# A change to a kernel

A Trainium2 kernel in raw Bass. Each change is traced through the code before it is run; then its result is given, and at the end why.

## The inputs

From the reference program:

~~~python
D_MODEL = 1024
BATCH = 1
SEQ = 1024
DEPTH = 1
DEC_BATCH = 8
DEC_SEQ = 1
PAST_LEN = 1024
PAGE_SIZE = 128
N_ADA = 6
EPS = 1e-6
NEG_INF = -1e30
ROPE_THETA = 500000.0
MLA_HEADS = 8
Q_LORA = 256
KV_LORA = 128
QK_NOPE = 64
QK_ROPE = 32
QK_DIM = QK_NOPE + QK_ROPE
V_HEAD = 64
LAT_DIM = KV_LORA + QK_ROPE
Q_BLOCK = 128
DIL_GROUPS = ((128, 1), (512, 4), (2048, 16))
N_DIL_GROUPS = 3
DIL_HEADS = 4
DIL_HEAD_DIM = 128
ROT_DIM = DIL_HEAD_DIM // 4
PEER_HEADS = 8
N_KEYS = 128
N_EXPERTS = N_KEYS * N_KEYS
PK_DIM = 256
PK_HALF = PK_DIM // 2
PEER_TOPK = 16
PEER_BLOCK = 256
O_KVL = Q_LORA
O_KR = O_KVL + KV_LORA
O_DIL = O_KR + QK_ROPE
O_GATE = O_DIL + 3 * N_DIL_GROUPS * DIL_HEADS * DIL_HEAD_DIM
IN_COLS = O_GATE + 2 * D_MODEL
MLA_OUT = MLA_HEADS * V_HEAD
DIL_OUT = DIL_HEADS * DIL_HEAD_DIM
kernel_name = 'hybrid_mla_dilated_peer_step'
~~~

The reference program's inputs, by name, type and shape:

~~~text
x_prompt: float32 [1, 1024, 1024]
x_sample: float32 [8, 1, 1024]
c_prompt: float32 [1, 1024]
c_sample: float32 [8, 1024]
cache_latent: float32 [1, 80, 128, 160]
state_dil0: float32 [1, 8, 128, 2, 4, 128]
state_dil1: float32 [1, 8, 512, 2, 4, 128]
state_dil2: float32 [1, 8, 1024, 2, 4, 128]
page_table: int32 [8, 8]
norm_mix_g: float32 [1, 1024]
norm_ffn_g: float32 [1, 1024]
w_ada: float32 [1, 1024, 6144]
b_ada: float32 [1, 6144]
w_in: float32 [1, 1024, 7072]
g_q_lora: float32 [1, 256]
g_kv_lora: float32 [1, 128]
w_uq: float32 [1, 256, 8, 96]
w_uk: float32 [1, 128, 8, 64]
w_uv: float32 [1, 128, 8, 64]
g_mla_qn: float32 [1, 96]
g_mla_kn: float32 [1, 96]
g_dil_qn: float32 [1, 128]
g_dil_kn: float32 [1, 128]
w_branch_mla: float32 [1, 512, 1024]
w_branch_dil: float32 [1, 512, 1024]
w_out: float32 [1, 1024, 1024]
w_pq: float32 [1, 1024, 2048]
sub_keys: float32 [1, 8, 2, 128, 128]
expert_u: float32 [1, 16384, 1024]
expert_v: float32 [1, 16384, 1024]
~~~

## The kernel

This version passes the check below. Parts that the changes do not touch are left out, as marked.

~~~python
from contextlib import ExitStack
import concourse.bass as bass
import math
import numpy as np
from concourse import mybir
F32 = mybir.dt.float32
F32R = mybir.dt.float32r
I32 = mybir.dt.int32
U32 = mybir.dt.uint32
BF16 = mybir.dt.bfloat16
ACT = mybir.ActivationFunctionType
ALU = mybir.AluOpType
AX = mybir.AxisListType
P = 128
D = 1024
KD = D // P
NPR = 1024
NSA = 8
# ... lines 19 to 22 left out
TILES = [(t * P, P) for t in range(NPR // P)] + [(NPR, NSA)]
# ... lines 24 to 31 left out
NG, DH, DE = 3, 4, 128
GW = DH * DE
RH = 16
PAGE, NPAGE, PAST = 128, 8, 1024
PH, NK, TOPK = 8, 128, 16
# ... lines 37 to 83 left out
def setup(nc, c, ctx, IN, OUT):
# ... lines 85 to 89 left out
    c.psum = ctx.enter_context(nc.psum_tensor("banks", [P, 8, 512], F32))
# ... lines 91 to 98 left out
    c.dram = {}
    def scratch(name, shape):
        c.dram[name] = nc.dram_tensor(name, shape, F32, kind="Internal").ap()
# ... lines 102 to 107 left out
    c.dram["tail_pick"] = nc.dram_tensor("tail_pick", (NSA, PH * TOPK), U32, kind="Internal").ap()
# ... lines 109 to 126 left out
        ins = pe.matmul(bank[:, 0:CH], c.ones[:, :], sq[:, k, :], start=(k == 0), stop=(k == n - 1))
# ... lines 128 to 137 left out
def stage_ada_and_norm(c):
# ... lines 139 to 141 left out
    with ExitStack() as ctx:
# ... lines 143 to 160 left out
        with nc.Block() as block:
            @block.sync
            def _(sp):
# ... lines 164 to 170 left out
                for dst, src in ((c.w_kv, "w_kv"), (c.w_uq, "w_uq"), (c.w_uk, "w_uk"), (c.w_uv, "w_uv")):
                    sp.dma_start(dst[:], IN[src]).then_inc(c.mla_in, 16)
                for dst, src in ((c.w_ukT, "w_ukT"), (c.own_key, "diag"), (c.table, "page_table")):
                    sp.dma_start(dst[:], IN[src]).then_inc(c.mla_sample_in, 16)
# ... lines 175 to 179 left out
            def _(act):
                for dst, src in ((bT, "b_adaT"), (c.gT, "gainsT"), (c.rows, "row_gains"), (c.ident, "ident"),
                                 (c.rot, "rot"), (c.masks, "masks"), (c.iota, "iota")):
                    act.dma_start(dst[:], IN[src]).then_inc(small_in, 16)
# ... lines 184 to 192 left out
                for i in range(NCH):
                    act.activation(root[:, i * CH:(i + 1) * CH], c.ps[1 + i][:, 0:CH], ACT.Sqrt,
                                   scale=1.0 / D, bias=c.eps[:]).then_inc(s["root"], 1)
# ... lines 196 to 263 left out
    ins = dve.tensor_tensor(out[:, :, RH:2 * RH], t[2], t[3], ALU.add)
# ... lines 265 to 268 left out
def stage_mla_project(c):
    nc, IN, OUT = c.nc, c.IN, c.OUT
    HB = MH // 2
    NT = len(TILES)
    with ExitStack() as ctx:
# ... lines 274 to 301 left out
        with nc.Block() as block:
            @block.sync
            def _(sp):
                for t, (t0, n) in enumerate(TILES):
                    sp.wait_ge(s["lat"], t + 1)
                    dst = OUT["latent_prompt"][t0:t0 + n] if n == P else OUT["latent_sample"]
                    sp.dma_start(dst, lat[t % 4][0:n, :]).then_inc(lat_out[t % 4], 16)
                for i in range(4):
                    sp.wait_ge(lat_out[i], 16 * ((NT + 3 - i) // 4))
            @block.tensor
            def _(pe):
# ... lines 313 to 326 left out
                def project(t):
                    t0, n = TILES[t]
# ... lines 329 to 382 left out
            def _(act):
# ... lines 384 to 411 left out
                def turned(t, mm, dst, done):
                    t0, n = TILES[t]
# ... lines 414 to 418 left out
                def turned_q(t):
                    t0, n = TILES[t]
                    turned(t, s["qT_mm"], c.QT[:, :, t0:t0 + n] if n == P else c.QTs, s["qT_copy"])
                def turned_k(t):
                    t0, n = TILES[t]
# ... lines 424 to 465 left out
            def _(dve):
# ... lines 467 to 516 left out
                dve.wait_ge(s["lat"], NT)
                dve.tensor_copy(c.lat_s[:], lat[(NT - 1) % 4][0:NSA, :])
def stage_attention(c, name, heads, width, QT, KT, V, span, finish, normed):
    nc = c.nc
    NT = NPR // P
    units = [(b, h) for b in range(NT) for h in range(heads)]
    U = len(units)
    HW = heads * width
# ... lines 525 to 530 left out
    with ExitStack() as ctx:
# ... lines 532 to 536 left out
        s = {t: c.sem(f"{name}_{t}") for t in "mm nmax exp turn copy pv out tile".split()}
        S = [c.ps[0:2], c.ps[2:4]]
        PT = c.ps[4:6]
        O = c.ps[6]
# ... lines 541 to 550 left out
        def values(pe, u):
# ... lines 552 to 559 left out
            ins.then_inc(s["pv"], 1)
        with nc.Block() as block:
# ... lines 562 to 586 left out
            def _(act):
                def exps(u):
# ... lines 589 to 595 left out
                    for j in range(0, w, 512):
                        n = min(512, w - j)
                        acc = ot[:, HW + heads + h:HW + heads + h + 1] if j == 0 else rs[:, 2 + u % 2:3 + u % 2]
                        ins = act.activation(prob[u % 2][:, j:j + n], S[u % 2][j // 512][:, 0:n], ACT.Exp,
                                             bias=ot[:, HW + h:HW + h + 1], accum_out=acc)
                    if w > 512:
                        c.astep(act, ins)
                        acc = ot[:, HW + heads + h:HW + heads + h + 1]
# ... lines 604 to 606 left out
                for u, (b, h) in enumerate(units):
                    if u + 1 < U:
                        exps(u + 1)
                    for i, (v, j0, n) in enumerate(turns):
                        if v == u:
                            act.wait_ge(s["turn"], i + 1)
                            if u >= 2:
                                act.wait_ge(s["pv"], u - 1)
# ... lines 615 to 622 left out
            def _(dve):
                def maxima(u):
# ... lines 625 to 627 left out
                    if h == 0 and b >= 2:
                        dve.wait_ge(finish.used, finish.per_tile * (b - 1))
                    bank = S[u % 2][m0 // 4]
                    at = (m0 % 4) * P
# ... lines 632 to 643 left out
                def outputs(u):
                    b, h = units[u]
                    ot = o[b % 2]
                    dst = ot[:, h * width:(h + 1) * width]
# ... lines 648 to 650 left out
                    if normed:
                        c.vstep(dve, dve.reciprocal(sm, sm))
                        dve.wait_ge(s["pv"], u + 1)
                        ins = dve.tensor_scalar(dst, src, sm, None, ALU.mult)
                    else:
                        dve.wait_ge(s["pv"], u + 1)
# ... lines 657 to 686 left out
class TurnOutput(Finish):
    per_tile = 1
    def __init__(self, c, dst):
        self.c, self.dst = c, dst
        self.used, self.copied = c.sem("mo_turned"), c.sem("mo_copied")
    def tensor(self, pe, b, o, s):
# ... lines 693 to 697 left out
        ins.then_inc(self.used, 1)
    def scalar(self, act, b, o, s):
        act.wait_ge(self.used, b + 1)
# ... lines 701 to 710 left out
def stage_mla_sample(c):
    nc, IN = c.nc, c.IN
    R = MH * NSA
# ... lines 714 to 717 left out
    with ExitStack() as ctx:
# ... lines 719 to 744 left out
        S = c.ps[6:8]
# ... lines 746 to 930 left out
def stage_dilated_project(c, g, w, wh, wl, sb, keys):
    nc, IN, OUT = c.nc, c.IN, c.OUT
    NB = len(TILES)
    if True:
# ... lines 935 to 945 left out
        def z_stores(v):
            ch, b = units[v]
            if b == NB - 1:
                dst = c.dram["q_dil_sample"][g].rearrange("(b f) -> b f", f=GW) if ch == 0 \
# ... lines 950 to 970 left out
        with nc.Block() as block:
# ... lines 972 to 978 left out
            def _(sp):
                for v in range(n_norm):
# ... lines 981 to 983 left out
                    for rows, dst in lots:
                        sp.dma_start(dst, z[v % 3][rows].rearrange("p h d -> p (h d)")).then_inc(k_out[v % 3], 16)
# ... lines 986 to 990 left out
                for b in range(NB):
# ... lines 992 to 994 left out
                    for rows, dst in lots:
                        src = c.dV[rows, b, :] if b < NB - 1 else c.dvs[:, g, :]
                        sp.dma_start(dst, src).then_inc(s["v_out"], 16)
# ... lines 998 to 1031 left out
            def _(act):
                def turned(v):
# ... lines 1034 to 1036 left out
                    if b == NB - 1:
                        dst = (c.dqs, c.dks)[ch][:, g]
                    else:
                        dst = (c.dQ, c.dK)[ch][:, :, b * P:(b + 1) * P]
# ... lines 1041 to 1043 left out
                for v, (ch, b) in enumerate(units):
# ... lines 1045 to 1049 left out
                    if ch == 2:
                        dst = c.dV[:, b, :] if b < NB - 1 else c.dvs[:, g, :]
                        act.activation(dst, src, ACT.Copy).then_inc(s["vcopy"], 1)
# ... lines 1053 to 1091 left out
class StoreOutput(Finish):
    def __init__(self, c, g, w):
        self.c, self.g = c, g
        self.used = c.sem(f"da{g}_stored")
# ... lines 1096 to 1129 left out
    def sync(self, sp, o, s):
        for b in range(NPR // P):
            sp.wait_ge(s["out"], DH * (b + 1))
            sp.dma_start(self.c.dram["o_group"][self.g][sub_slice(self.g, b)], o[b % 2][:]).then_inc(self.used, 16)
        sp.wait_ge(self.used, self.per_tile * (NPR // P))
class StoreAndScore(StoreOutput):
# ... lines 1136 to 1141 left out
        part = lambda i: room[:, i * 2 * GW:(i + 1) * 2 * GW].rearrange("p (b f) -> p b f", f=GW)
        self.key, self.query = [part(i) for i in range(2)], [part(2 + i) for i in range(2)]
    def load(self, sp, i):
# ... lines 1145 to 1149 left out
        sp.dma_start(self.query[i % 2], q.unsqueeze(0).to_broadcast([n, 2, GW])).then_inc(self.pair_in[i % 2], 16)
    def after_output(self, dve, u, o, att):
        c = self.c
        i, part = divmod(u, 4)
# ... lines 1154 to 1163 left out
    def sync(self, sp, o, s):
        self.load(sp, 0)
        self.load(sp, 1)
        for b in range(NPR // P):
            sp.wait_ge(s["out"], DH * (b + 1))
            sp.dma_start(self.c.dram["o_group"][self.g][sub_slice(self.g, b)], o[b % 2][:]).then_inc(self.used, 16)
# ... lines 1170 to 1172 left out
        sp.wait_ge(self.used, self.per_tile * (NPR // P))
class LastKeys:
# ... lines 1175 to 1177 left out
    def load_last(self, sp, room):
        g, n, step = NG - 1, P // 2, GROUPS[NG - 1][1]
        for i, landed in enumerate(self.landed):
            state = self.c.IN[f"state{g}"][2 * i:2 * i + 2, 0:step * (n - 1) + 1:step, 0:GW]
            for k in range(2):
                at = slice(k * n, (k + 1) * n)
                q = self.c.dram["q_dil_sample"][g, (2 * i + k) * GW:(2 * i + k + 1) * GW]
                sp.dma_start(room[at, 2 * i], state[k]).then_inc(landed, 16)
                sp.dma_start(room[at, 2 * i + 1], q.unsqueeze(0).to_broadcast([n, GW])).then_inc(landed, 16)
    def score_last(self, dve, i, room):
# ... lines 1188 to 1191 left out
        for k in range(2):
            at = slice(k * n, (k + 1) * n)
            ins = dve.tensor_reduce(c.scoresT[at, g, :, 2 * i + k], q[at].rearrange("p (h e) -> p h e", e=DE), AX.X, ALU.add)
        c.vstep(dve, ins)
class Combine(Finish):
# ... lines 1197 to 1208 stand in the diff
        at = 0
        flat = self.w[1][:].rearrange("p k n -> p (k n)")
        def take(*shape):
            nonlocal at
            n, at = math.prod(shape), at + math.prod(shape)
            return flat[:, at - n:at]
        self.x = [take(2, GW).rearrange("p (g n) -> p g n", n=GW) for i in range(2)]
        last = take(2, GW)
        self.ors = last.rearrange("p (g n) -> p g n", n=GW)
        self.qz = last[:, 0:NG * DH * (R + NSA)].rearrange("p (g n) -> p g n", g=NG)
        self.pT = take(NG, NSA, self.M).rearrange("p (g b m) -> p g b m", g=NG, m=self.M)
        self.stats = take(2, NT, 2 * DH).rearrange("p (g t h) -> p g t h", g=2, h=2 * DH)
# ... lines 1221 to 1226 left out
        self.m = sb("m", [P, NT, DH])
# ... lines 1228 to 1235 left out
        self.O, self.N4 = [c.ps[1], c.ps[3]], c.ps[5]
# ... lines 1237 to 1247 left out
    def gpsimd(self, pool, s):
# ... lines 1249 to 1259 left out
        for n in range(NSA // 2):
            pool.wait_ge(s["pv"], DH * (n + 1))
# ... lines 1262 to 1264 left out
    def after_maxima(self, dve, u, o, att):
# ... lines 1266 to 1275 left out
        dve.tensor_tensor(e[:, 0:2], self.least.unsqueeze(1).to_broadcast([P, 2, DH]), self.stats[:, :, b, 0:DH], ALU.subtract)
        dve.tensor_tensor(e[:, 2], self.least, nm, ALU.subtract).then_inc(s["diff"], 1)
    def after_output(self, dve, u, o, att):
        b, h = divmod(u, DH)
        c, s, R = self.c, self.s, self.R
        if u == 0:
            c.vstep(dve, dve.memset(self.qz, 0.0))
# ... lines 1283 to 1289 stand in the diff
            dve.wait_ge(s["exp"], b + 1)
            dve.tensor_tensor(den[:, 0:2], e[:, 0:2], self.stats[:, :, b, DH:], ALU.mult)
            c.vstep(dve, dve.tensor_tensor(den[:, 2], e[:, 2], o[b % 2][:, GW + DH:GW + 2 * DH], ALU.mult))
            c.vstep(dve, dve.tensor_reduce(self.sum, self.den, AX.X, ALU.add))
            c.vstep(dve, dve.reciprocal(self.inv, self.sum))
            dve.tensor_tensor(e, e, self.inv.unsqueeze(1).to_broadcast([P, NG, DH]), ALU.mult).then_inc(s["weights"], 1)
        if u == 5:
# ... lines 1297 to 1299 left out
            c.vstep(dve, dve.tensor_tensor(
                self.sc[:, :, P:], self.N1[0:R, 0:NG * NSA].rearrange("p (g k) -> p g k", k=NSA),
# ... lines 1302 to 1307 stand in the diff
            dve.tensor_scalar(self.sc[:], self.sc[:], self.st[0:R, 2:3], None, ALU.mult).then_inc(s["norm"], 1)
    def begin(self, dve):
# ... lines 1310 to 1321 left out
                c.vstep(dve, ins)
        ins.then_inc(s["y"], 1)
# ... lines 1324 to 1331 stand in the diff
        s, x = self.s, self.x[b % 2]
        act.wait_ge(self.x_in[b % 2], 16 * (b // 2 + 1))
        act.wait_ge(s["weights"], b + 1)
# ... lines 1335 to 1343 left out
    def after_copy(self, act, u):
        b, h = divmod(u, DH)
        s, R = self.s, self.R
# ... lines 1347 to 1353 stand in the diff
        if u == 10:
# ... lines 1355 to 1360 stand in the diff
            for g in range(NG):
                act.activation(self.pT[:, g, :, 0:DH].rearrange("p b h -> p h b"),
# ... lines 1363 to 1365 left out
    def scalar(self, act, b, o, s):
        if b < self.NT - 1:
            return
# ... lines 1369 to 1376 stand in the diff
            for g in range(NG):
                pe.transpose(self.N0[0:R, g * P:(g + 1) * P], c.scoresT[:, g].rearrange("p h b -> p (h b)"), c.ident[:, :])
# ... lines 1379 to 1391 left out
        if 19 <= u < 19 + NG * NSA // 2:
            if u == 19:
                pe.wait_ge(s["ptc"], 1)
            for n in (2 * (u - 19), 2 * (u - 19) + 1):
# ... lines 1396 to 1398 left out
                ins = pe.matmul(self.O[b // 4][b % 4 * M:(b % 4 + 1) * M, :].rearrange("p (h e) -> p h e", e=DE),
                                self.pT[:, g, b, :],
                                self.V[g][b] if g == 1 else
                                self.V[g][b if g == 0 else b // 2].rearrange("p (h e) -> p h e", e=DE),
                                start=(g == 0), stop=(g == NG - 1))
# ... lines 1404 to 1418 stand in the diff
            for g in range(NG):
                pe.matmul(out, c.dvs[:, g, h * DE:(h + 1) * DE], self.pTn[:, g, h * NSA:(h + 1) * NSA],
                          start=(g == 0), stop=False)
            if h == 0:
                pe.wait_ge(t["o_rows"], 2)
            for i in range(2):
                ins = pe.matmul(out[:, 4 * i:4 * i + 4], self.ors[:, i, h * DE:(h + 1) * DE], picked[:, h],
                                start=False, stop=(i == 1))
        ins.then_inc(t["out"], 1)
def stage_mix(c):
    nc, IN = c.nc, c.IN
    KO, HP, G, NE = GW // P, 2 * PH, 2, EARLY * P
# ... lines 1431 to 1435 left out
    NB, RB = MIX_BATCHES, 2
# ... lines 1437 to 1439 left out
    with ExitStack() as ctx:
# ... lines 1441 to 1443 left out
        w2, wl2 = zip(*(same_place(c, ctx, [P, D], [(f"mx_w{i}", F32), (f"mx_w_low{i}", F32R)]) for i in range(2)))
        wh2 = [sb(f"w_high{i}", [P, D], F32R) for i in range(2)]
        ringR, ring = same_place(c, ctx, [P, RB * G, 2 * D], [("mx_rows_high", F32R), ("mx_rows", F32)])
        w = [flat(t[:]) for t in w2] + [flat(ring[:, i, 0:D]) for i in range(2)]
# ... lines 1448 to 1461 left out
        acc, h_row = c.acc0, c.o_mlaT[:, :, 0:NE]
        s = {n: c.sem("mx_" + n) for n in ("w_hi w_lo mm sig y y_hi y_lo out_mm out stored sq sum root inv xn h2 "
# ... lines 1464 to 1475 left out
        Q, S = c.ps[6], c.ps[7]
# ... lines 1477 to 1502 left out
        with nc.Block() as block:
            @block.sync
            def _(sp):
# ... lines 1506 to 1513 left out
                def branch(n):
                    if n >= 2:
                        sp.wait_ge(s["mm"], branch_freed(n - 2))
                    for dst, src in ((wb[n % 2][:, 0:KO], IN["w_mla"][n % KD]), (wb[n % 2][:, KO:], IN["w_dilb"][n % KD])):
                        sp.dma_start(dst, src).then_inc(wb_in[n % 2], 16)
# ... lines 1519 to 1525 left out
                def keep(p):
                    for m in range(KD):
                        sp.wait_ge(s["out"], m + 1 if p == 0 else O1 + 2 * (m + 1))
                        sp.dma_start(c.dram["x1_dram"][:, m, own(p)], x[:, m, own(p)]).then_inc(s["stored"], 16)
# ... lines 1530 to 1566 left out
            def _(pool):
                pool.wait_ge(s["half_tile"], 1)
                for b in range(NB):
                    for j in range(G):
# ... lines 1571 to 1573 left out
                        at = c.expert0[:, b * G + j:b * G + j + 1]
# ... lines 1575 to 1578 left out
            def _(pe):
# ... lines 1580 to 1644 left out
                for u in range(S1, len(SUBS)):
                    gated(u)
                    if u == S1 + ROUTER_AT:
                        pe.wait_ge(s["keys_in"], 16)
                        pe.wait_ge(s["h2"], KD)
# ... lines 1650 to 1664 left out
            def _(act):
# ... lines 1666 to 1681 left out
                def roots(p):
                    act.wait_ge(s["sum"], (p + 1) * KD)
                    n0 = PASSES[p][0][0]
                    for n, (c0, c1) in enumerate(PASSES[p]):
                        act.activation(sq_at(p, 2)[:, c0 - n0:c1 - n0], c.ps[n][:, 0:c1 - c0], ACT.Sqrt,
                                       scale=1.0 / D, bias=c.eps[:]).then_inc(s["root"], 1)
                def modulate(p, cols):
                    act.wait_ge(s["stored"], 16 * KD * (p + 1))
                    for k in range(KD):
                        act.wait_ge(s["xn"], p * KD + k + 1)
                        act.activation(x[:, k, cols], c.x_normed[:, k, cols], ACT.Identity, scale=gs[:, k, 0:1],
                                       bias=sh[:, k, 0:1]).then_inc(s["h2"], 1)
# ... lines 1694 to 1698 left out
                def copied_scores(n):
# ... lines 1700 to 1702 left out
                    act.activation(sc, S[:, 0:NE].rearrange("p (t k) -> p t k", k=NK), ACT.Copy).then_inc(s["sc_copy"], 1)
                def weights(b):
# ... lines 1705 to 1724 left out
                for z in range(len(SUBS) - S1):
# ... lines 1726 to 1728 left out
                    if z == ROUTER_AT:
# ... lines 1730 to 1734 left out
                        for half, bank in enumerate((S, Q)):
                            act.wait_ge(s["h_mm"], half + 1)
                            act.activation(h_row[:, 2 * half:2 * half + 2], bank[:, :].rearrange("p (k n) -> p k n", n=NE),
                                           ACT.Copy).then_inc(s["h_copy"], 1)
# ... lines 1739 to 1755 left out
            def _(dve):
# ... lines 1757 to 1797 left out
                def top16(part, hp):
                    T = lambda t, at: c.top_of(t)[0][:, hp // 2, hp % 2, at:at + 8]
# ... lines 1800 to 1820 left out
                def dot(b):
                    if b == 0:
                        dve.wait_ge(s["h_copy"], 2)
# ... lines 1824 to 1859 left out
                for z in range(len(SUBS) - S1):
# ... lines 1861 to 1864 left out
                    if z == ROUTER_AT:
                        for hp in range(HP):
                            dve.wait_ge(s["sc_copy"], hp + 1)
                            for part in range(4):
                                top16(part, hp)
                                dve.wait_ge(s["top"], hp * 4 + part + 1)
# ... lines 1871 to 1893 left out
class Picks:
    def __init__(self, c, ctx, order, name, expert, gate, space, axes=None):
        sb = lambda t, shape, dt=F32: ctx.enter_context(c.nc.sbuf_tensor(name + t, shape, dt))
        self.c, self.order = c, order
        HH = PH // 2
# ... lines 1899 to 1902 left out
        self.part = sb("part", [P, 2, HH, TOPK], U32)
# ... lines 1904 to 1915 left out
    def best_pairs(self, dve, t, half):
        c, n = self.c, TILES[t][1]
        HH = PH // 2
# ... lines 1919 to 1941 left out
    def indices(self, dve, t, half):
        c, n = self.c, TILES[t][1]
        HH = PH // 2
        hs = slice(half * HH, (half + 1) * HH)
        four = [n, HH, TOPK, TOPK]
        besti = self.besti[0:n, hs]
        part, power, turned = self.part[0:n], self.power[0:n], self.turned[0:n]
# ... lines 1949 to 1982 left out
    def finish(self, dve, t, gate, expert=None, first=0):
        c, n, at = self.c, TILES[t][1], self.order.index(t) + 1
        dve.wait_ge(self.exp, at)
        c.vstep(dve, dve.tensor_reduce(self.st[0:n, 0], self.best[0:n], AX.X, ALU.add))
        c.vstep(dve, dve.reciprocal(self.st[0:n, 1], self.st[0:n, 0]))
        ins = dve.tensor_tensor(gate[0:n].rearrange("p (h k) -> p h k", k=TOPK), self.best[0:n],
                                self.st[0:n, 1].unsqueeze(2).to_broadcast([n, PH, TOPK]), ALU.mult)
# ... lines 1990 to 1993 left out
        dve.wait_ge(self.done, at)
def stage_ffn(c):
    nc, IN, OUT = c.nc, c.IN, c.OUT
    HP = 2 * PH
    NT = len(TILES)
    NE = EARLY * P
    CL = (TOK - NE) // 2
    LATE = list(range(EARLY, NT))
    SPARSE, DENSE = [0, 1, 2, 3, 4, NT - 1], [5, 6, 7]
    NS = len(SPARSE)
    TAIL = NS - 1
    D0, ND = TILES[DENSE[0]][0], P * len(DENSE)
    G, RB = 2, 5
# ... lines 2007 to 2015 left out
    LATE_PER = 3
# ... lines 2017 to 2019 left out
    BQ = GBLK // 4
    DENSE0 = BP
    RQ, QB = 4, 4
# ... lines 2023 to 2027 left out
    PIECES |= {PICK0 + at + 2 * k: (t, k) for t, at in zip(DENSE[1:], (4, 14)) for k in range(5)}
    PIECES |= {PICK0 + 27 + 3 * k: (2, k) for k in range(5)}
    PIECES |= {first[i + 1] - 12 + 2 * k: (SPARSE[i + 1], k) for i in range(ON_PE, TAIL - 1) for k in range(5)}
    PIECES |= {first[TAIL] - 30 + 2 * k: (NT - 1, k) for k in range(5)}
    TAIL_OUT, TAIL_BACK = 118, 122
    ROWS_ORDER = [0] + list(range(2, NS)) + [1]
# ... lines 2034 to 2036 left out
    def dense_at(B):
        n, k = divmod(B - DENSE0, 3)
        return 2 * n + k if 0 <= 2 * n + k < NK and n >= 0 and k < 2 else None
# ... lines 2040 to 2046 left out
    with ExitStack() as ctx:
        sb = lambda t, shape, dt=F32: ctx.enter_context(nc.sbuf_tensor("ff_" + t, shape, dt))
        pk = Picks(c, ctx, ORDER, "pk_", None, None, None,
                   c.spare[:, 16 * P:18 * P].rearrange("p (j h k) -> p j h k", j=2, k=TOPK))
        ring = sb("rows", [P, RS, 2 * D])
# ... lines 2052 to 2058 stand in the diff
        dots = sb("dots", [P, RB, G])
        act_of = sb("gelu", [P, RB, G])
        a = sb("a", [P, RB, G])
        ts = sb("tail_y", [P, KD, NSA])
        ownerT = sb("ownerT", [P, NSA])
        pick_t = sb("pick_tail", [P, TAILB * G], U32)
        gate_t = sb("gate_tail", [P, TAILB * G])
# ... lines 2066 to 2071 stand in the diff
        sc2 = part(5 * D + 4 * CL, len(LATE) * NK).rearrange("p (n e) -> p n e", e=NK)
        second = ring[:, FEW * G:FEW * G + 4].rearrange("p r f -> p (r f)")
        stage = [t.rearrange("p (a n) -> p a n", n=GBLK) for t in (second, part(0, NK * GBLK))]
        u = [part(i * D, D).rearrange("p (k e) -> p k e", e=P) for i in range(4)]
        v = [part((4 + i) * D, D) for i in range(4)]
        hot1 = [c.h2[:, r, 0:4 * NK].rearrange("p (q e) -> p q e", e=NK) for r in range(RQ)]
        hot2 = [c.h2[:, RQ + r, 0:4 * NK].rearrange("p (q e) -> p q e", e=NK) for r in range(RQ)]
        pick_last = c.spare[:, DB * G * P + D:DB * G * P + D + P]
        pick_places = [c.h2[:, n, 4 * P:5 * P] for n in range(KD)] + [pick_last]
        pick = lambda j, at: pick_places[3 * j + at // P][:, at % P:at % P + 1]
        GB = ND // GBLK // 2
        g2 = [c.h2[:, k:k + 2, 0:ND].rearrange("p s (b a n) -> p s b a n", b=GB, n=GBLK) for k in (0, 6)]
        blocks = lambda t: t.rearrange("p (s b n) -> p s b n", s=2, n=GBLK)
        ge = [c.h2[:, 2 + i, 0:ND] for i in range(2)]
        ad = [c.h2[:, 4 + i, 0:ND] for i in range(2)]
        hd = c.h2[:, :, D0:D0 + ND]
# ... lines 2088 to 2090 left out
        h_out = [c.sem(f"ff_h_out{i}") for i in range(2)]
# ... lines 2092 to 2094 left out
        s = {n: c.sem("ff_" + n) for n in ("keys_in q_mm q_copy sc_mm sc_copy top small_in tail_out tail_in "
                                           "h_mm h_copy h_in dot gelu a diag psum accc sum turn half p_mm p_copy hot1 hot2 "
                                           "hot_mm hot_copy s_mm d_gelu d_a y_mm d_out d_turn early hot2_act half_tile").split()}
        Q, S, T = c.psum[:, 0:2], c.psum[:, 2:4], c.psum[:, 7]
        HB = [c.psum[:, i] for i in range(QB)]
# ... lines 2100 to 2105 stand in the diff
        def x1_at(n):
            return (n % 3, n // 3 + 1) if n <= TAIL else (n - TAIL + 2, 1)
        def top16(dve, part, tiles, hp):
            T = lambda t, a: c.top_of(t)[0][0:TILES[t][1], hp // 2, hp % 2, a:a + 8]
            I = lambda t, a: c.top_of(t)[1][0:TILES[t][1], hp // 2, hp % 2, a:a + 8]
            for i, t in enumerate(tiles):
                n = TILES[t][1]
                if part == 0:
                    ins = dve.max(T(t, 0), sc[0:n, i])
                elif part == 1:
                    dve.max_index(I(t, 0), T(t, 0), sc[0:n, i])
                    ins = dve.match_replace(sc2[0:n, i], T(t, 0), sc[0:n, i], NEG)
                elif part == 2:
                    ins = dve.max(T(t, 8), sc2[0:n, i])
                else:
                    ins = dve.max_index(I(t, 8), T(t, 8), sc2[0:n, i])
            ins.then_inc(s["top"], 1)
        with nc.Block() as block:
            @block.sync
            def _(sp):
                sp.dma_start(keys, IN["keysT"]).then_inc(s["keys_in"], 16)
                sp.dma_start(ownerT[:], IN["ownerT"]).then_inc(s["small_in"], 16)
                for n in range(HP):
                    if n >= 2:
                        sp.wait_ge(s["q_mm"], n - 1)
                    sp.dma_start(w[n % 2], IN["w_pq"][n]).then_inc(w_in[n % 2], 16)
                    if n == 1:
# ... lines 2133 to 2139 stand in the diff
                    sp.dma_start(gates[k].rearrange("p a n -> p (a n)"), stage[k % 2].rearrange("p a n -> p (a n)"))\
                      .then_inc(g_out[k % 2], 16)
                sp.wait_ge(s["hot_copy"], QUADS)
                for i in range(8):
                    cut = slice(i * NK // 8, (i + 1) * NK // 8)
# ... lines 2145 to 2155 left out
                for e in range(NK):
                    if e + 2 < NK:
                        load_u(e + 2)
                    if e % 2 == 0:
# ... lines 2160 to 2162 left out
                        sp.wait_ge(g_part[e * 8 // NK], 16)
# ... lines 2164 to 2171 left out
                    if e == TAIL_OUT:
                        sp.wait_ge(pk.done, len(ORDER))
                        sp.dma_start(c.dram["tail_pick"], pk.expert[TAIL % 2][0:NSA]).then_inc(s["tail_out"], 16)
                        sp.dma_start(c.dram["tail_gate"], pk.gate[TAIL % 2][0:NSA]).then_inc(s["tail_out"], 16)
# ... lines 2176 to 2181 left out
            def _(pool):
                for B, (i, b) in enumerate(batches):
                    t0, n = TILES[SPARSE[i]]
# ... lines 2185 to 2197 left out
                    for j in range(G):
                        r = place[B] * G + j
                        at = picks[:, b * G + j:b * G + j + 1]
# ... lines 2201 to 2205 left out
                    if b == 10 and 1 <= i:
                        t1, m = TILES[SPARSE[i + 1]]
                        for k in range(2):
                            pool.wait_ge(h_out[k], 32)
                        pool.wait_ge(s["dot"], first[i])
                        src, dst = c.dram["h_rows"][t1:t1 + m], h_row[(i + 1) % 2]
                        if i + 1 == TAIL:
                            src = src.unsqueeze(1).to_broadcast([NSA, P // NSA, D])
                            for k in range(NSA):
                                pool.dma_start(dst[k * (P // NSA):(k + 1) * (P // NSA)], src[k])\
                                    .then_inc(s["h_in"], 16)
                        else:
                            pool.dma_start(dst[:], src).then_inc(s["h_in"], 16)
            @block.vector
            def _(dve):
# ... lines 2221 to 2228 left out
                pk.prepare(dve)
                def early_sums(B):
                    i = batches[B][0]
# ... lines 2232 to 2239 stand in the diff
                        if n:
                            dve.wait_ge(s["early"], n)
                        if fresh and j == 0:
# ... lines 2243 to 2247 left out
                def sums(B):
                    i, b = batches[B]
                    y = acc[i % 2]
                    dve.wait_ge(s["a"], B + 1)
                    for j in range(G):
                        r = place[B] * G + j
                        v, weight = rows[r][:, D:2 * D], a[:, place[B], j:j + 1]
# ... lines 2255 to 2262 left out
                def add_out(n, t):
# ... lines 2264 to 2267 left out
                    src = T.rearrange("p (m q) -> p m q", q=P)[:, :, 0:m]
# ... lines 2269 to 2280 left out
                for B, (i, b) in enumerate(batches):
                    if B in first[0:2]:
                        dve.wait_ge(s["h_copy"], NS if i else 1)
# ... lines 2284 to 2287 left out
                    for j in range(G):
                        r = place[B] * G + j
                        dve.wait_ge(rows_in[r], 16 * uses[B])
                        ins = dve.tensor_tensor_reduce(rows[r][:, 0:D], rows[r][:, 0:D], h_row[i % 2][:], 1.0, 0.0,
# ... lines 2292 to 2295 left out
                    hp, part = divmod(B - 3, LATE_PER)
                    if 0 <= hp < HP:
                        if part == 0:
                            dve.wait_ge(s["sc_copy"], hp + 1)
                        for q in ((0,), (1,), (2, 3))[part]:
                            top16(dve, q, LATE, hp)
                            dve.wait_ge(s["top"], hp * 4 + q + 1)
# ... lines 2303 to 2309 left out
                    for q in quads_at(B):
                        if q % (P // 4) == 0:
                            dve.wait_ge(s["p_copy"], q // (P // 4) + 1)
                        if q >= RQ:
                            dve.wait_ge(s["hot_mm"], q - RQ + 1)
                        for k in range(4):
                            at = 4 * q + k
                            ins = dve.tensor_scalar(hot1[q % RQ][:, k], c.iota[:], pick(0, at), pick(2, at),
                                                    ALU.is_equal, ALU.mult)
# ... lines 2319 to 2328 stand in the diff
                        dve.wait_ge(s["d_gelu"], e + 1)
                        if e >= 2:
# ... lines 2331 to 2340 left out
                for k, t in enumerate(DENSE):
                    add_out(NS + k, t)
            @block.scalar
            def _(act):
# ... lines 2345 to 2351 left out
                def scores(n, tiles):
# ... lines 2353 to 2360 left out
                    if full < len(tiles):
                        at = full % 4 * NK
                        ins = act.activation(sc[0:NSA, full], S[0:NSA, full // 4, at:at + NK], ACT.Copy)
                    ins.then_inc(s["sc_copy"], 1)
                def weights(B):
# ... lines 2366 to 2382 left out
                def load_x1(n, t):
                    k, use = x1_at(n)
                    t0, m = TILES[t]
                    if use > 1:
                        act.wait_ge(stored[k], 16 * (use - 1))
                    act.dma_start(x1[k][:, :, 0:m], c.dram["x1_dram"][:, :, t0:t0 + m]).then_inc(x_in[k], 16)
                def store_out(n, t):
                    k, _ = x1_at(n)
                    t0, m = TILES[t]
                    act.wait_ge(s["half"], 2 * (n + 1))
# ... lines 2393 to 2415 stand in the diff
                        load_x1(i - 1, SPARSE[i - 1])
                    if 1 <= i < TAIL and b == 56:
# ... lines 2418 to 2423 left out
                    if hp < HP and part == LATE_PER - 1:
                        scores(hp, LATE)
                    if B in PIECES and PIECES[B][1] == 3:
                        pk.exps(act, PIECES[B][0])
                    if B - 1 in PIECES and PIECES[B - 1][1] == 4 and PIECES[B - 1][0] in DENSE:
                        k = DENSE.index(PIECES[B - 1][0])
                        act.wait_ge(s["p_mm"], k + 1)
                        for j in range(3):
                            ins = act.activation(pick_places[3 * j + k], T[:, j * P:(j + 1) * P], ACT.Copy)
                        ins.then_inc(s["p_copy"], 1)
                    for q in quads_at(B):
# ... lines 2435 to 2438 left out
                        if q >= RQ:
                            act.wait_ge(s["hot_mm"], q - RQ + 1)
                        for k in range(4):
                            ins = act.activation(hot2[q % RQ][:, k], c.iota[:], ACT.Abs, scale=-1.0, bias=pick(1, 4 * q + k))
                        c.astep(act, ins)
                        act.activation(hot2[q % RQ], hot2[q % RQ], ACT.Relu, scale=-1.0, bias=1.0)\
                           .then_inc(s["hot2_act"], 1)
                    for q in quads_at(B - 1):
# ... lines 2447 to 2455 left out
                        at = 4 * (q % BQ)
# ... lines 2457 to 2460 left out
                    if e is not None:
# ... lines 2462 to 2464 left out
                        act.activation(ge[e % 2], SD[:, 0:ND], ACT.Gelu).then_inc(s["d_gelu"], 1)
# ... lines 2466 to 2468 left out
                for j, t in enumerate(DENSE):
                    act.wait_ge(s["y_mm"], NK)
                    dst = rows[j][:, 0:D].rearrange("p (a q) -> p a q", a=2)
                    if j == 0:
                        act.wait_ge(s["sum"], (len(batches) - BP) * G)
                    act.activation(dst, Y[j], ACT.Copy).then_inc(s["d_out"], 1)
# ... lines 2475 to 2479 left out
            def _(pe):
                def scores(n, tiles):
# ... lines 2482 to 2485 left out
                    for i, t in enumerate(tiles):
                        t0, m = TILES[t]
                        ins = pe.matmul(S[0:m, i // 4, (i % 4) * NK:(i % 4 + 1) * NK], qT[n % 2][:, t0 - t00:t0 - t00 + m],
                                        keys[:, n % HP, :], start=True, stop=True)
                    ins.then_inc(s["sc_mm"], 1)
                def turn_out(n, t):
# ... lines 2492 to 2494 left out
                    elif n < TAIL:
                        pe.wait_ge(s["sum"], (first[n + 1] - BP) * G)
                    elif n == TAIL:
# ... lines 2498 to 2501 left out
                    src = acc[n % 2] if n <= TAIL else rows[n - NS]
                    for half in range(2):
# ... lines 2504 to 2507 left out
                        for k in range(KD // 2):
                            f = half * KD // 2 + k
                            cols = slice(f * P, (f + 1) * P)
                            if n == TAIL:
                                ins = pe.matmul(T[:, k * P:k * P + m], src[:, cols], ownerT[:], start=True, stop=True)
                            else:
                                ins = pe.transpose(T[:, k * P:(k + 1) * P], src[:, cols], c.ident[:, :])
                        ins.then_inc(s["turn"], 1)
# ... lines 2516 to 2527 stand in the diff
                def late_queries(hp, k):
                    n = hp
# ... lines 2530 to 2533 left out
                    for i in range(2):
                        ins = pe.matmul(Q[:, i, 0:CL], w[n % 2][:, k, :], c.h2[:, k, NE + i * CL:NE + (i + 1) * CL],
# ... lines 2536 to 2538 left out
                def turn_picks(k):
                    pe.wait_ge(pk.done, ORDER.index(DENSE[k]) + 1)
                    if k == 0:
                        pe.wait_ge(s["h_copy"], NS)
# ... lines 2543 to 2545 left out
                    for j, src in enumerate((ax[:, 0], ax[:, 1], pk.gate[2][:])):
                        ins = pe.transpose(T[:, j * P:(j + 1) * P], src, c.ident[:, :])
                    ins.then_inc(s["p_mm"], 1)
                def hots(q):
                    pe.wait_ge(s["hot1"], q + 1)
                    pe.wait_ge(s["hot2_act"] if q % 2 else s["hot2"], q // 2 + 1)
                    if q >= QB:
                        pe.wait_ge(s["hot_copy"], q - QB + 1)
                    elif q == 0:
# ... lines 2555 to 2559 left out
                for B, (i, b) in enumerate(batches[0:BP]):
                    hp, part = divmod(B, LATE_PER)
# ... lines 2562 to 2616 left out
def build_program(nc, IN, OUT, upto=99, dbg=None):
    with ExitStack() as ctx:
# ... lines 2619 to 2621 left out
        c.ident, c.ones, c.iota = right_side(c, late, dict(ident=[P, P], ones=[P, P], iota=[P, NK]))
        REGION = KD * (1 + NSA) + ADA * KD + ROWG + (NG + 1) * len(TILES) * 2 * RH + 3 * P + 2 * MH * NSA + LAT
        region, = right_side(c, late, dict(region=[P, REGION]))
        with ExitStack() as outs, ExitStack() as early:
            at = 0
            def take(*shape):
                nonlocal at
                n, at = math.prod(shape[1:]), at + math.prod(shape[1:])
# ... lines 2630 to 2704 left out
        c.h2 = c.x_mix
# ... lines 2706 to 2709 left out
def dump(nc, c, dbg):
    s = c.sem("dbg")
    with nc.Block() as block:
        @block.sync
        def _(sp):
            for i, (dst, src) in enumerate(dbg(c)):
                sp.dma_start(dst, src).then_inc(s, 16)
# ... lines 2717 to 2728 left out
def lay_out(x):
# ... lines 2730 to 2762 left out
    at = np.arange(P) // (P // NSA) == np.arange(NSA)[:, None]
# ... lines 2764 to 2785 left out
def kernel(**inputs):
# ... lines 2787 to 2792 left out
    OUT = {k: nc.dram_tensor("out_" + k, shape, F32, kind="ExternalOutput").ap() for k, shape in OUTS.items()}
# ... lines 2794 to 2801 left out
~~~

## The check

Each version is built for the chip and then run in the instruction-level simulator with its race detector on. The run must end, and the outputs must be finite and agree with the reference within bounds. A version can fail by a data race, a semaphore race, a deadlock, NaN or inf, wrong values, a read of memory that it has not written, or a refusal by the build. The simulator fills memory that was never written with NaN and refuses most reads of bytes that still belong to an earlier tile. The race detector takes semaphore waits and drains, with what follows from them, as order. Queue order serves between TensorE's matmuls and transposes, except in the row-tile case below; on another engine it does not order a compute instruction's write after an earlier compute instruction's read, whatever the distance. It also counts as data races, when nothing orders them, two engines on one PSUM bank and 32-partition quadrant, reads included; two matmuls from different row tiles of one tiling mode into one bank and quadrant; and two Pool instructions in which different Q7 cores both read or both write the same 16 partitions, the cores being counted from each operand's start partition. A wait on an engine's compute instruction covers its earlier compute instructions. Most reads of SBUF or PSUM bytes last written under another tensor's name are refused, padding included.

## Change 1, to the kernel above

~~~diff
--- before.py
+++ after.py
@@ -1197,12 +1197,13 @@
     per_tile = 1
     turn_at = 3
     R, M, NT = DH * NSA, P // 4, NPR // P
+    LAST_PV = 18 + NG * NSA // 2
     def __init__(self, c, g, w):
         self.c, self.w = c, w
         names = ("stats_in diag_in diff exp weights first y turn copied zero qz new nmax s_exp norm pt ptc pv "
                  "o_rows out v_in0 v_in1 v_in2").split()
         self.s = {t: c.sem("cs_" + t) for t in names}
-        self.used = self.s["y"]
+        self.used = self.s["weights"]
         self.x_in = [c.sem(f"cs_x_in{i}") for i in range(2)]
     def space(self, room, ctx):
         c, NT, R = self.c, self.NT, self.R
@@ -1283,7 +1284,7 @@
             for g in range(NG):
                 ins = dve.tensor_copy(self.qz[:, g].rearrange("p (h x) -> p h x", x=R + NSA)[:, :, 0:NSA], c.dqs[:, g])
             ins.then_inc(s["qz"], 1)
-        if h == 0 and b:
+        if h == 1 and b:
             self.mix(dve, b - 1, o, att)
         if h == DH - 1:
             e, den = self.e[b % 2], self.den.rearrange("p h g -> p g h")
@@ -1302,6 +1303,9 @@
                 self.diag[0:R].unsqueeze(1).to_broadcast([R, NG, NSA]), ALU.add))
             dve.tensor_reduce(self.st[0:R, 0:1], self.sc[:].rearrange("p g k -> p (g k)"), AX.X, ALU.max, negate=True)\
                .then_inc(s["nmax"], 1)
+        if u == self.LAST_PV:
+            dve.wait_ge(s["pv"], 1)
+            dve.tensor_copy(self.ors[:, 1], self.O[1][:]).then_inc(s["o_rows"], 1)
         if u == 13:
             dve.wait_ge(s["s_exp"], 1)
             c.vstep(dve, dve.reciprocal(self.st[0:R, 2:3], self.st[0:R, 1:2]))
@@ -1324,8 +1328,6 @@
     def vector(self, dve):
         s, c = self.s, self.c
         self.mix(dve, self.NT - 1, self.o, self.att)
-        dve.wait_ge(s["pv"], 1)
-        dve.tensor_copy(self.ors[:, 1], self.O[1][:]).then_inc(s["o_rows"], 1)
         dve.wait_ge(s["out"], 1)
         dve.tensor_copy(c.o_dilT[:, :, NPR:TOK], self.N4[:, 0:self.R].rearrange("p (h b) -> p h b", b=NSA))
     def scaled(self, act, b):
@@ -1347,7 +1349,7 @@
         if h == 2:
             act.wait_ge(s["diff"], b + 1)
             act.activation(self.e[b % 2], self.e[b % 2], ACT.Exp).then_inc(s["exp"], 1)
-        if h == 0 and b:
+        if h == 1 and b:
             self.scaled(act, b - 1)
         if h == 0 and b >= 2:
             self.turned(act, b - 2)
@@ -1355,6 +1357,9 @@
             act.wait_ge(s["nmax"], 1)
             act.activation(self.sc[:], self.sc[:], ACT.Exp, bias=self.st[0:R, 0:1], accum_out=self.st[0:R, 1:2])\
                .then_inc(s["s_exp"], 1)
+        if u == self.LAST_PV + 1:
+            act.wait_ge(s["pv"], 1)
+            act.activation(self.ors[:, 0], self.O[0][:], ACT.Copy).then_inc(s["o_rows"], 1)
         if u == 17:
             act.wait_ge(s["zero"], 1)
             act.wait_ge(s["pt"], 1)
@@ -1369,8 +1374,6 @@
         self.scaled(act, b)
         self.turned(act, b - 1)
         self.turned(act, b)
-        act.wait_ge(self.s["pv"], 1)
-        act.activation(self.ors[:, 0], self.O[0][:], ACT.Copy).then_inc(self.s["o_rows"], 1)
     def beside(self, pe, u):
         c, s, R, M = self.c, self.s, self.R, self.M
         if u == 3:
@@ -1404,15 +1407,17 @@
             if n == NG * NSA - 1:
                 ins.then_inc(s["pv"], 1)
     def tensor(self, pe, b, o, s):
-        c, t, R = self.c, self.s, self.R
+        c, t = self.c, self.s
+        if b == self.NT - 1:
+            self.sample_outputs(pe)
         pe.wait_ge(t["y"], b + 1)
         if b:
             pe.wait_ge(t["copied"], b)
         for k in range(GW // P):
             ins = pe.transpose(c.ps[7][:, k * P:(k + 1) * P], self.x[b % 2][:, 0, k * P:(k + 1) * P], c.ident[:, :])
         ins.then_inc(t["turn"], 1)
-        if b < self.NT - 1:
-            return
+    def sample_outputs(self, pe):
+        c, t = self.c, self.s
         picked = c.ident[:].rearrange("p (k h) -> p h k", h=self.M)
         for h in range(DH):
             out = self.N4[:, h * NSA:(h + 1) * NSA]
@@ -2052,7 +2057,6 @@
         rows = [ring[:, i] for i in range(RS)]
         h_row = [sb(f"h_row{i}", [P, D]) for i in range(2)]
         acc = [c.acc0, sb("acc1", [P, D])]
-        transit = [acc[1], h_row[1]]
         x1 = [c.spare[:, DB * G * P:DB * G * P + D].rearrange("p (k n) -> p k n", n=P), c.h2[:, :, 3 * P:4 * P], c.h2[:, :, 4 * P:5 * P]]
         x1 += [rows[8 + i // 2][:, i % 2 * D:(i % 2 + 1) * D].rearrange("p (k n) -> p k n", n=P) for i in range(3)]
         diag = c.spare[:, 0:DB * G * P].rearrange("p (b j e) -> p b j e", j=G, e=P)
@@ -2066,6 +2070,7 @@
         room = sb("room", [P, NK * GBLK])
         part = lambda at, n: room[:, at:at + n]
         w = [part(i * D, D).rearrange("p (k e) -> p k e", e=P) for i in range(2)]
+        transit = [part((4 + i) * D, D) for i in range(NS - 2)]
         keys = part(2 * D, HP * NK).rearrange("p (n e) -> p n e", e=NK)
         qT = [part(4 * D + i * 2 * CL, 2 * CL) for i in range(2)]
         sc = part(4 * D + 4 * CL, len(LATE) * NK).rearrange("p (n e) -> p n e", e=NK)
@@ -2100,6 +2105,7 @@
         A = c.psum[:, 4:6]
         Y = [c.psum[:, 2 * j:2 * j + 2] for j in range(len(DENSE))]
         SD = c.psum[:, 6]
+        TT = (T, SD)
         gate2 = c.mod[:, 5]
         gates = c.dram["gates_dram"]
         half_rows = [slice(h * 512, (h + 1) * 512) for h in range(2)]
@@ -2133,7 +2139,7 @@
                         for i in range(2, NS):
                             t0, m = TILES[SPARSE[i]]
                             sp.wait_ge(s["h_copy"], i)
-                            sp.dma_start(c.dram["h_rows"][t0:t0 + m], transit[i % 2][0:m]).then_inc(h_out[i % 2], 16)
+                            sp.dma_start(c.dram["h_rows"][t0:t0 + m], transit[i - 2][0:m]).then_inc(h_out[i % 2], 16)
                 KL = QUADS // BQ - 1
                 for k in range(KL):
                     sp.wait_ge(s["hot_copy"], (k + 1) * BQ)
@@ -2232,8 +2238,6 @@
                     y = acc[i]
                     dve.wait_ge(s["a"], B + 1)
                     fresh = i and B - LATE_PER not in ON_VEC
-                    if fresh:
-                        dve.wait_ge(h_out[0], 32)
                     for j in range(G):
                         r, n = place[B] * G + j, (by_vec(B) - 1) * G + j
                         v, weight = rows[r][:, D:2 * D], a[:, place[B], j:j + 1]
@@ -2319,10 +2323,10 @@
                         ins.then_inc(s["hot1"], 1)
                         if q % 2:
                             continue
-                        for k in range(4):
-                            at = 4 * q + k
-                            ins = dve.tensor_scalar(hot2[q % RQ][:, k], c.iota[:], pick(1, at), None, ALU.is_equal)
-                        ins.then_inc(s["hot2"], 1)
+                        at, four = 4 * q, [P, 4, NK]
+                        dve.tensor_tensor(hot2[q % RQ], c.iota[:].unsqueeze(1).to_broadcast(four),
+                                          pick_places[3 + at // P][:, at % P:at % P + 4].unsqueeze(2).to_broadcast(four),
+                                          ALU.is_equal).then_inc(s["hot2"], 1)
                     e = dense_at(B)
                     if e is not None:
                         dve.wait_ge(g_in[e // 2 % 2], 32 * (e // 4 + 1))
@@ -2393,23 +2397,22 @@
                     act.dma_start(OUT["yT"][:, :, t0:t0 + m], x1[k][:, :, 0:m]).then_inc(stored[k], 16)
                 def sum_copy(i):
                     act.wait_ge(s["psum"], by_pe(first[i + 1] - 1))
-                    if i:
-                        act.wait_ge(h_out[0], 32)
                     act.activation(acc[i][:].rearrange("p (a q) -> p a q", a=2), A, ACT.Copy).then_inc(s["accc"], 1)
                 for k, i in enumerate(ROWS_ORDER):
                     n = TILES[SPARSE[i]][1]
-                    if k >= 3:
-                        act.wait_ge(h_out[i % 2], 16 * ((k - 1) // 2))
                     for half in range(2):
                         act.wait_ge(s["h_mm"], 2 * k + half + 1)
-                        dst = transit[i % 2] if i >= 2 else h_row[i]
-                        ins = act.activation(dst[0:n, half_rows[half]], T[0:n, :], ACT.Copy)
+                        dst = transit[i - 2] if i >= 2 else h_row[i]
+                        ins = act.activation(dst[0:n, half_rows[half]], TT[half][0:n, :], ACT.Copy)
                         if half == 0:
                             ins.then_inc(s["d_turn"], 1)
                     ins.then_inc(s["h_copy"], 1)
                 for B, (i, b) in enumerate(batches):
                     hp, part = divmod(B, LATE_PER)
                     if hp < HP and part == LATE_PER - 1:
+                        if hp == 0:
+                            for k in range(2):
+                                act.wait_ge(h_out[k], 16 * (NS - 2) // 2)
                         queries(hp, CL, 2)
                     weights(B)
                     if 1 <= i < TAIL and b == 20:
@@ -2516,12 +2519,10 @@
                 for k, i in enumerate(ROWS_ORDER):
                     t0, n = TILES[SPARSE[i]]
                     for half in range(2):
-                        if half:
-                            pe.wait_ge(s["d_turn"], k + 1)
-                        elif k:
-                            pe.wait_ge(s["h_copy"], k)
+                        if k:
+                            pe.wait_ge(s["h_copy"] if half else s["d_turn"], k)
                         for m in range(KD // 2):
-                            ins = pe.transpose(T[0:n, m * P:(m + 1) * P], c.h2[:, half * KD // 2 + m, t0:t0 + n],
+                            ins = pe.transpose(TT[half][0:n, m * P:(m + 1) * P], c.h2[:, half * KD // 2 + m, t0:t0 + n],
                                                c.ident[:, :])
                         ins.then_inc(s["h_mm"], 1)
                 pe.wait_ge(s["keys_in"], 16)
~~~

### Trace

1. Hunks in order.
   - Combine gains `LAST_PV = 18 + NG * NSA // 2`, and `used` moves from `y` to `weights`.
   - DVE `mix` and ACT `scaled` move from h == 0 to h == 1.
   - The `ors[:, 1]` copy (bank ps[3]) moves to DVE unit 30. The `ors[:, 0]` copy (ps[1]) moves to ACT unit 31. Both still increment `o_rows`.
   - `sample_outputs` (PE, N4 = ps[5]) now precedes the last tile's x transposes.
   - FFN: `transit` moves from acc[1]/h_row[1] to four D-wide parts of `room`. `TT = (T, SD)` uses banks 7 and 6. The `h_out` waits before sums and copies go, and one arrives before `queries(0)`.
   - `hot2` on DVE becomes one `tensor_tensor`.
   - The PE row loop waits on `d_turn` or `h_copy` by half.

2. `used`. `maxima` has `if h == 0 and b >= 2: dve.wait_ge(finish.used, finish.per_tile * (b - 1))`. For b = 2 this needs weights >= 1, given by DVE at unit 3, issued before maxima(8). For b = 7 it needs 6, given at unit 23, before maxima(28). The statistics in `o[b%2][:, GW+DH:]` are read by the instruction before the reductions, so `weights` covers them before ACT may overwrite them.

3. Does tile b's output overwrite `o[b%2]` while `mix(b-2)` still reads it, now that `y` is no longer awaited there? DVE queue order does not help a write after a read. `mix(b-2)` is issued at unit (b-1, 1). At (b-1, 3) come `c.vstep` calls on later DVE instructions, and a wait on an engine's compute instruction covers its earlier compute instructions. For b = 2: mix(0) at unit 5, vsteps at unit 7, first output write at unit 8. The same chain covers `e[b%2]`, provided `mix` waits for `first`, whose lines are left out. ACT's product in x must be awaited before DVE can add to it, so ACT's reads of e are behind that wait.

4. Can the h == 1 shift deadlock? ACT at (b, 1) runs `scaled(b-1)`, needing weights >= b from DVE unit (b-1, 3): earlier. DVE at (b, 1) then needs ACT's `first`; ACT reaches it after exps of the next unit. PE's `tensor(b)` waits `y` b + 1; `turn_at = 3` suggests unit (b+1, 3), past (b+1, 1), though the PE calling lines are left out. ACT's `turned(b-2)` at (b, 0) still follows PE's transpose in tile b-1. No cycle appears in the printed lines.

5. LAST_PV: 18 + 3·8//2 = 30; units run 0 to 31. `beside` runs pairs for 19 <= u < 31; u = 19 gives n = 0, 1, a middle u = 25 gives 12, 13, and u = 30 gives 22, 23, where cs `pv` increments. DVE at unit 30 waits `pv` 1 after having signalled its attention output. ACT at unit 31 waits the same. PE's beside(30) needs no result from these copies.

6. `ors` shares bytes with `qz`: `last` has 1024 columns, and qz takes 3·4·40 = 480, inside ors[:, 0]. Is qz still being read? The `pv` wait covers every earlier PE instruction, and the score matmuls precede the exponentials at unit 10. Both views belong to w[1], so the name rule holds. Banks ps[1] and ps[3] were already written by `beside` during attention, so the scores do not use them. No other writer is printed after unit 30.

7. `sample_outputs` earlier: it writes ps[5], which is also the second of `PT = c.ps[4:6]`. Could ACT still be reading a turned block there? PE's final value matmuls consume the copied blocks, so PE has awaited the last ACT copy before `tensor(7)`. pTn precedes use through the `ptc` wait at unit 19, if it is copied with pT; that copy's line is left out. `o_rows` >= 2 needs both engines, so one increment cannot satisfy it. Then PE waits `y` 8 from mix(7), which needs ACT's `scaled(7)`, independent of `out`. DVE waits `out` after mix(7). This finishes. The method uses only c, t and self, so dropping R breaks no name.

8. `transit`: NS = 6, so four parts cover room columns 4D to 8D; v already extends to 8D, so the range exists. Copies in order [0, 2, 3, 4, 5, 1] make row i copy number i, matching `sp.wait_ge(s["h_copy"], i)`. Each i has its own part, so the dropped reuse wait is not needed. The tail uses transit[3][0:8], both halves written.

9. What else lives in 4D to 8D? qT, sc and sc2, and later `stage[1]` and v. The weights `w` take 0 to 2D and `keys` 16·128 = 2D after it: disjoint from transit. The first qT write is ACT's `queries(0)` at B = 2, after `h_out[k]` >= 16*4//2 = 32. Rows 2 and 4 go to h_out[0], 3 and 5 to h_out[1], so 32 is the full count of each, as the Trainium skill's page on DMA requires for landed data. sc follows on ACT; DVE's sc2 follows `sc_copy`. sp issues these DMAs at n == 1, before any `q_mm` wait, so ACT's wait is met.

10. Removed waits on acc[1]: acc[1] and h_row[1] no longer feed a DMA in that phase, so early sums and `sum_copy` have no transit read to respect. DVE still waits `h_copy` 6 before h_row[1].

11. TT: at k = 0 both banks are written without a wait. At k = 1 half 0, `d_turn` >= 1 means T was copied; half 1, `h_copy` >= 1 means SD was copied. At k = 5 the values are 5 and 5. ACT awaits 2k + half + 1 on `h_mm`, in PE order. Overlapped accesses are in different banks, 6 against 7, which the Trainium skill's PSUM page allows. A covers 4 and 5, Q and S cover 0 to 3, so bank 6 is free then. Later T use waits `h_copy` NS in `turn_picks`, which also precedes dense SD use.

12. `hot2`: output h2[:, 4 + r, 0:512] as [P, 4, 128]; iota broadcasts over 4, picks over 128. at = 4q never crosses a 128 boundary, and indices 3 to 5 match `pick(1, at)`. Picks sit at columns 512 to 639, disjoint from the output. Both SBUF inputs start at partition 0, so the VectorE quadrant hazard in the Trainium skill is absent. The `p_copy` and `hot_mm` waits stand before it, and one increment per even q keeps `q // 2 + 1`.

13. Forecast: no fault follows. The riskiest new access is transit over qT/sc, closed by `act.wait_ge(h_out[k], 16 * (NS - 2) // 2)`; next is `used = weights`, closed by the vsteps at h == DH - 1. Remaining doubt lies in the omitted loop order.

Verdict before the run: it passes the check (chance of passing: 83 in 100).

### Result

The version passed the check. It also gave the right result on a Trainium2 chip.

## Why change 1 passed

A near version deadlocked:

~~~text
DeadlockException: Deadlock detected!
simulate(): machine quiescent with 19 timeline(s) still parked — deadlock:
  Core 0: DVE waits for an instruction of its own.
  The program has branches, so an instruction said to be still to come may never run.
  Core 0: DVE is stuck at I-12447 (TensorTensor, kernel.py:633): cs_y (Sem136) is 0 and must be >= 1. DVE I-12463 (TensorScalarPtr, kernel.py:1323) would add 1, but comes 12 instructions after this wait, on the same engine; 7 more instructions would add to it.
[cut]
~~~

From that version to this one:

~~~diff
--- before.py
+++ after.py
@@ -1204,5 +1204,5 @@
                  "o_rows out v_in0 v_in1 v_in2").split()
         self.s = {t: c.sem("cs_" + t) for t in names}
-        self.used = self.s["y"]
+        self.used = self.s["weights"]
         self.x_in = [c.sem(f"cs_x_in{i}") for i in range(2)]
     def space(self, room, ctx):
~~~

The easiest place to break is the reuse wait in `maxima`: `if h == 0 and b >= 2: dve.wait_ge(finish.used, finish.per_tile * (b - 1))`. It stands on DVE, the engine that must itself produce the awaited increment. `self.used = self.s["weights"]` keeps it satisfiable: for b = 2 it needs 1, and DVE increments `weights` in `after_output` of unit 3.

The near version keeps `self.used = self.s["y"]`, and that line is the whole difference. `y` is incremented at the end of `mix`, which for tile 0 now runs in unit 5. Its message shows DVE stuck with `cs_y` at 0, needing 1. The only instruction that would add 1 next is DVE I-12463, 12 instructions later on the same engine; 7 more follow, eight in all, one per tile. An engine that blocks on its own later increment never gets there.

So `maxima` for unit 8 is likely issued before `mix(0)` in unit 5. That lead is inferred, since DVE's unit loop is left out. `weights` from unit 3 lies before it. The deciding rule comes from the message: DVE waits for an instruction of its own.

The weaker signal is still safe for `o[b % 2]`: the `c.vstep` waits of unit 7 cover `mix(0)`'s reads before unit 8 writes its output.

The trace in hindsight. The forecast was right. Step 2 decided it: `weights` reaches 1 in unit 3 and 6 in unit 23, ahead of the waits for units 8 and 28. Step 3 added that `mix(0)` in unit 5 is covered by the `c.vstep` waits of unit 7.



Step 4 rested on left-out PE calls and on what `turn_at = 3` "suggests"; step 3 on the unseen wait for `first`. Step 6 inferred that scores avoid `ps[1]` and `ps[3]`, although `S` names both. Step 7 relied on the unseen `pTn` copy. The pass settles these doubts for the simulator; the separate chip run gave the right result. The trace did not ask what `y` would have done, which the near version shows.

To carry over. When work that increments a semaphore is moved later on an engine, find every wait on that semaphore on the same engine, look-ahead calls included, and check that the needed increment is still issued before each wait.
